# A change to a kernel

A Trainium2 kernel in raw Bass. Each change is traced through the code before it is run; then its result is given, and at the end why.

## The inputs

From the reference program:

~~~python
D_MODEL = 1024
BATCH = 1
SEQ = 256
DEPTH = 1
N_META = 16
BLOCK = 128
LEAD_PAD = BLOCK - N_META
SB_HEAD_DIM = 64
SB_WIDTH = D_MODEL // 2
SB_HEADS = SB_WIDTH // SB_HEAD_DIM
HG_HEAD_DIM = 128
HG_WIDTH = D_MODEL - SB_WIDTH
HG_HEADS = HG_WIDTH // HG_HEAD_DIM
MIX_WIDTH = SB_WIDTH + HG_WIDTH
IN_SPLITS = [SB_WIDTH, SB_WIDTH, SB_WIDTH, HG_WIDTH, HG_WIDTH, HG_WIDTH, HG_WIDTH]
IN_PROJ_WIDTH = sum(IN_SPLITS)
N_GROUPS = 4
EXPERTS_PER_GROUP = 8
N_EXPERTS = N_GROUPS * EXPERTS_PER_GROUP
TOP_K_IN_GROUP = 2
EXPERT_FF = D_MODEL // 2
MOE_BLOCK = 128
EPS = 1e-6
DEPTH_2 = 2
N_MEM = 256
HEAD_DIM = 64
MAIN_W = 3 * D_MODEL // 4
N_HEADS = MAIN_W // HEAD_DIM
MEM_HEADS = 4
MEM_W = D_MODEL - MAIN_W
MEM_HEAD_DIM = MEM_W // MEM_HEADS
MIX_W = MAIN_W + MEM_W
NSA_KV_HEADS = 1
NSA_KV_W = NSA_KV_HEADS * HEAD_DIM
CMP_LEN = 32
CMP_STRIDE = 16
CMP_HIDDEN = 4 * HEAD_DIM
SLC_BLOCK = 64
SLC_TOPK = 16
WINDOW = 512
NSA_Q_CHUNK = 64
FORCE_SCORE = 1.0e4
MOBA_BLOCK = 256
def setup_inputs(seed=0):
    out = dict(first_inputs(seed))
    for name, value in second_inputs(seed + 1).items():
        if name != "x":
            out[name + "_2"] = value
    return out
def setup_inputs(seed=0):
    import zlib
    import numpy as np
    out = dict(_drawn_inputs(seed))
    spreads = {}
    factors = {'hg_gain': 3.282,
     'g_ffn': 2.777,
     'b_router_group': 7.214,
     'b_router_expert': 6.059,
     'g_final': 2.701,
     'a_cmp_pe_k_2': 8.0,
     'a_cmp_w1_k_2': 3.085,
     'a_cmp_w2_k_2': 3.262,
     'a_cmp_pe_v_2': 6.098,
     'a_w_mem_kv_2': 2.828,
     'b_w_mem_kv_2': 2.88,
     'ffn_conv_b_2': 8.0}
    for name, (base, spread) in spreads.items():
        noise = np.random.default_rng([zlib.crc32(name.encode()), seed]).standard_normal(out[name].shape)
        drawn = base * np.exp(spread * noise) if base else spread * noise
        out[name] = jnp.asarray(drawn.astype(out[name].dtype))
    for name, factor in factors.items():
        out[name] = (out[name] * factor).astype(out[name].dtype)
    return out
~~~

## The kernel

This version passes the check below. Parts that the changes do not touch are left out, as marked.

~~~python
from contextlib import ExitStack
import concourse.bass as bass
import numpy as np
from concourse import mybir
F32 = mybir.dt.float32
BF16 = mybir.dt.bfloat16
U8 = mybir.dt.uint8
U32 = mybir.dt.uint32
I32 = mybir.dt.int32
ALU = mybir.AluOpType
ACT = mybir.ActivationFunctionType
AX = mybir.AxisListType
P = 128
T = 256
TB = T // P
D = 1024
KT = D // P
# ... lines 18 to 20 left out
RING = 6
HALF = 512
SB_HEADS, SB_D = 8, 64
HG_HEADS = 4
GROUPS, PER_GROUP = 4, 8
EXPERTS = GROUPS * PER_GROUP
FF_E = 512
HEADS, HD = 12, 64
PAIRS = HEADS // 2
MEM = 256
MEM_PAIRS = 2
SCALE = HD ** -0.5
CMP_LEN, CMP_STRIDE, CMP_HID = 32, 16, 256
N_CMP = (T - CMP_LEN) // CMP_STRIDE + 1
CMP_PAD = 16
BUCKETS, MAX_DIST = 32, 128
D_FF = 2816
FFT = D_FF // P
STEPS_F = FFT // 2
SLOTS = 64
PASSES = T // SLOTS
ALPHA = 4.0 ** 0.25
EPS, LN_EPS = 1e-6, 1e-5
# ... lines 44 to 49 stand in the diff
DIST_FWD = 512
FWD_ZERO = (CMP_PAD - 1) * CMP_STRIDE + CMP_LEN - 1
PACK = {"g_mix": (0, 8), "g_ffn": (8, 8), "lb": (16, 8), "sb_gain": (24, 4), "hg_gain": (28, 4),
        "pe_k": (32, 16), "pe_v": (48, 16), "conv_b": (64, 44), "g_final": (108, 8)}
PACK_ROWS = 116
CONV_ROWS = 3 * FFT
LAYER_PACK = {"ln1_g": (CONV_ROWS, 8), "ln1_b": (CONV_ROWS + 8, 8), "ln2_g": (CONV_ROWS + 16, 8), "ln2_b": (CONV_ROWS + 24, 8)}
LAYER_ROWS = CONV_ROWS + 32
def bucket_table():
    def rows(dist):
        n = np.maximum(dist, 0)
        half = BUCKETS // 2
        nf = np.maximum(n, 1).astype(np.float32)
        large = half + (np.log(nf / half) / np.float32(np.log(MAX_DIST / half)) * (BUCKETS - half)).astype(np.int32)
        bucket = np.where(n < half, n, np.minimum(large, BUCKETS - 1))
        out = np.zeros((BUCKETS + 1, len(dist)), np.float32)
        out[bucket, np.arange(len(dist))] = dist >= 0
        out[BUCKETS] = dist < 0
        return out
    return np.concatenate([rows(T - 1 - np.arange(DIST_REV)), rows(np.arange(DIST_FWD) - FWD_ZERO)], 1)
def ring_units():
    order = [("mem_kv_a", 0), ("mem_kv_b", 0)]
    order += [("w_in", c) for c in (4, 3, 5, 6, 0, 1, 2)]
# ... lines 73 to 86 left out
class Jobs:
    def __init__(self, banks):
        self.jobs, self.at, self.banks = [], {}, banks
    def add(self, name, engine, n):
        self.at[name] = len(self.jobs)
        self.jobs += [engine] * n
    def add_part(self, name, i, engine):
        self.at[name, i] = len(self.jobs)
        self.jobs.append(engine)
    def number(self, name, i=0):
        return self.at[name, i] if (name, i) in self.at else self.at[name] + i
    def bank(self, name, i=0):
# ... lines 99 to 102 left out
def first_block_order():
    return [("hgg", 0), ("kmT", 0), ("s0", 0), ("hgg", 1), ("k1T", 0), ("s1", 0),
            ("sbq", 0), ("level", 0), ("sbq", 1), ("level", 1), ("sbk", 0), ("level", 2), ("sbk", 1), ("level", 3),
            ("sbk", 2), ("level", 4), ("sbk", 3), ("level", 5), ("sbv", 0), ("level", 6), ("sbv", 1), ("level", 7),
            ("sbv", 2)]
def plan_jobs():
    j = Jobs(4)
    j.add("memT", "A", 4)
    j.add("mem_a", "A", 2)
    j.add("mem_b", "A", 2)
    j.add("pack", "A", 1)
    j.add("dist", "A", 2)
    j.add("aT", "V", KT)
    j.add("hgf", "A", 4)
    j.add("hgq", "A", 2)
    j.add("hgi", "A", 3)
    for what, i in first_block_order():
        if what in ("kmT", "s0", "k1T", "s1"):
            j.add(what, "V" if what == "s1" else "A", 1)
        elif what == "level":
            j.add(f"level{i}", "V", 2)
        else:
            j.add_part(what, i, "A")
    for i in range(16 + 2):
        if i < 16:
# ... lines 128 to 134 stand in the diff
    j.add("router", "V", 1)
    j.add("pos", "V", 1)
    j.add("cbT", "V", 1)
    j.add("xTa", "A", 3)
    j.add("xTa_last", "V", 1)
    j.add("a_q", "A", 3)
    j.add("a_kv", "A", 2)
    j.add("a_v", "A", 1)
    j.add("cmp_h", "A", 1)
    j.add("cmp_hT", "A", 2)
    j.add("cmp_kv", "A", 1)
    j.add("cmp_l", "V", 2)
    j.add("a_qm", "A", 1)
    j.add("cmp_pT", "A", 2)
    j.add("a_out", "V", 4)
    j.add("xTf0", "A", 3)
    j.add("xTf0_last", "V", 1)
    j.add("xTb", "A", 3)
    j.add("xTb_last", "V", 1)
    j.add("b_k", "A", 3)
    j.add("b_v", "A", 4)
    j.add("b_q", "A", 3)
    j.add("b_qm", "A", 1)
    j.add("b_out", "V", 4)
    j.add("xTf1", "A", 3)
    j.add("xTf1_last", "V", 1)
# ... lines 161 to 173 left out
def build(nc, x, meta_tokens, lb_logits, g_mix, w_in, sb_gain, hg_gain, w_out, g_ffn, w_router_group,
# ... lines 175 to 183 left out
    with ExitStack() as ctx:
        def sb(name, shape, dt=F32):
            return ctx.enter_context(nc.sbuf_tensor(name, shape, dt))
        def sem(name):
            return ctx.enter_context(nc.semaphore(name))
        bank = [ctx.enter_context(nc.psum_tensor(f"bank{i}", [P, HALF], F32)) for i in range(8)]
        ring = sb("ring", [P, RING, UNIT])
        X = sb("X", [P, TB, D])
        R = sb("R", [P, TB, D])
        XT = sb("XT", [P, KT, S1])
        rowvec = sb("rowvec", [P, 2, D])
# ... lines 195 to 198 left out
        zeros = sb("zeros", [P, HALF], BF16)
# ... lines 200 to 223 left out
        logf = take(4 * S1, 4, S1)
# ... lines 225 to 229 left out
        lev = [take(4 * T, 4, T) for _ in range(2)]
        at_score = used[0]
        score = take(8 * P, 8, P)
        at_hgi = used[0]
        hgi = take(3 * HALF, 3, HALF)
        hgg = take(2 * HALF, 2, HALF)
        S0 = take(HALF)
        S1t = take(HALF)
# ... lines 238 to 241 left out
        meta = arena[0:META, at_beta:at_beta + D]
        pack = view(at_score, 3 * P, 3, P)
        junk = view(at_lev, D)
        zm = [view(at_lev + 4 * T + i * S1, S1) for i in range(2)]
        rflat = R[:, :, :].rearrange("p a b -> p (a b)")
# ... lines 247 to 250 left out
        sbv = vflat[:, 0:3 * HALF].rearrange("p (a b) -> p a b", b=HALF)
        kT_rows = vflat[:, 3 * HALF:4 * HALF]
# ... lines 253 to 268 left out
        turned_sb = [take(HALF) for _ in range(2)]
        hidden_T = [v[:, 0:256] for v in turned_sb]
        give = [v[:, 256:HALF] for v in turned_sb]
        gated = take(TB * 4 * SLOTS, TB, 4 * SLOTS)
        yrow = [take(HALF) for _ in range(2)]
# ... lines 274 to 291 left out
        mixT = XT[:, :, 0:T]
        memT = XT[:, :, 0:MEM]
# ... lines 294 to 303 left out
        job_done = sem("job_done")
        emptied_a, emptied_v = sem("emptied_a"), sem("emptied_v")
# ... lines 306 to 308 left out
        stat_ready = sem("stat_ready")
        lbound_ready = sem("lbound_ready")
        hg_sig, hg_f, hg_log, hg_q = sem("hg_sig"), sem("hg_f"), sem("hg_log"), sem("hg_q")
        hg_arg, hg_exp, hg_fac = sem("hg_arg"), sem("hg_exp"), sem("hg_fac")
        z_ready, sig_ready, w_ready, wT_ready, sb_out = (sem("z_ready"), sem("sig_ready"), sem("w_ready"),
                                                        sem("wT_ready"), sem("sb_out"))
        wT_used = sem("wT_used")
# ... lines 316 to 349 left out
        def to_fill(pe, name, i=0):
            n = jobs.number(name, i)
            if n >= jobs.banks:
                engine, count = jobs.emptied(n - jobs.banks)
                pe.wait_ge(emptied[engine], count)
            return bank[n % jobs.banks]
        def filled(engine, name, i=0):
            n = jobs.number(name, i)
            engine.wait_ge(job_done, n + 1)
            return bank[n % jobs.banks]
        def wait_emptied(engine, name, i=0):
            who, count = jobs.emptied(jobs.number(name, i))
            engine.wait_ge(emptied[who], count)
# ... lines 363 to 368 left out
            def step(instruction):
                count[0] += 1
                instruction.then_inc(semaphore, 1)
                engine.wait_ge(semaphore, count[0])
# ... lines 373 to 386 left out
        def sm(at, n):
            return small[:, at:at + n]
# ... lines 389 to 394 left out
        def _(sp):
# ... lines 396 to 425 left out
            def wait_read(n):
                what, c = units[n]
                if (what, c) in last_job:
                    sp.wait_ge(job_done, jobs.number(*last_job[what, c]) + 1)
# ... lines 430 to 435 left out
            def load(n):
# ... lines 437 to 445 left out
                elif what[:-1] == "ffn_out":
                    rows = slice(c * 4 * P, min((c + 1) * 4 * P, D_FF))
# ... lines 448 to 457 left out
            sp.dma_start(R[:, :, :], mem_2[0].rearrange("(b p) d -> p b d", p=P)).then_inc(in_mem, 16)
            load(0)
            sp.dma_start(X[:, :, :], x[0].rearrange("(b p) d -> p b d", p=P)).then_inc(in_x, 16)
# ... lines 461 to 492 left out
            with sp.Fori(1, EXPERTS // 2) as i:
                for u in range(6):
                    n = base + u
                    w = (w_expert_gate, w_expert_up, w_expert_down)[u % 3]
                    rows = w.shape[2]
                    src = w[0].rearrange("e k n -> (e k) n")[bass.ds(i * (2 * rows) + (u // 3) * rows, rows), :]
# ... lines 499 to 503 left out
            with sp.If(more > 0):
                for k in ("gate", "up", "down"):
                    sp.wait_ge(moe[k], EXPERTS)
                with sp.Fori(0, more) as p:
                    with sp.Fori(0, EXPERTS // 2) as i:
                        sp.wait_ge(ov["done"], p * EXPERTS + i * 2 + 1)
                        for u in range(6):
                            w = (w_expert_gate, w_expert_up, w_expert_down)[u % 3]
                            rows = w.shape[2]
                            src = kmaj(w[0].rearrange("e k n -> (e k) n")[bass.ds(i * (2 * rows) + (u // 3) * rows, rows), :])
# ... lines 514 to 517 left out
            for tb in range(TB):
                sp.wait_ge(ln_done, 8 + tb)
                sp.dma_start(out[0, tb * P:(tb + 1) * P, :], X[:, tb, :]).then_inc(stored, 16)
            sp.wait_ge(stored, 16 * TB)
        @block.tensor
        def _(pe):
            def transposes(name, i, pairs):
                out_bank = to_fill(pe, name, i)
                for (rows, at, n), src in pairs:
                    last = pe.transpose(out_bank[0:rows, at:at + n], src, ident[0:n, 0:n])
                last.then_inc(job_done, 1)
            def product(dst, pairs):
                for k, (lhsT, rhs) in enumerate(pairs):
                    last = pe.matmul(dst, lhsT, rhs, start=k == 0, stop=k == len(pairs) - 1)
                return last
            def to_cols(name, rows, tiles=KT):
                for j in range(tiles // 2):
                    transposes(name, j, [((P, r * T + tb * P, P), rows[:, tb, (2 * j + r) * P:(2 * j + r + 1) * P])
                                         for r in range(2) for tb in range(TB)])
            def normed_to_cols(name, before):
                for tb in range(TB):
                    pe.wait_ge(normed, before + tb + 1)
                    for j in range(2):
                        transposes(*((name + "_last", 0) if (tb, j) == (1, 1) else (name, 2 * tb + j)), [((P, r * P, P), X[:, tb, (4 * j + r) * P:(4 * j + r + 1) * P]) for r in range(4)])
# ... lines 542 to 546 left out
            to_cols("memT", R)
            wait_emptied(pe, "memT", 3)
            for key, name in (("mem_kv_a", "mem_a"), ("mem_kv_b", "mem_b")):
                w = wait_weights(pe, (key, 0)).rearrange("p (k n) -> p k n", n=HALF)
                b = to_fill(pe, name, 0)
                for m in range(2):
                    last = product(b[:, m * MEM:(m + 1) * MEM], [(w[:, k, m * P:(m + 1) * P], memT[:, k, :]) for k in range(KT)])
                last.then_inc(job_done, 1)
                b = to_fill(pe, name, 1)
                for m in range(2):
                    last = product(b[:, m * MEM:(m + 1) * MEM], [(memT[:, k, m * P:(m + 1) * P], w[:, k, MEM:2 * MEM]) for k in range(KT)])
                last.then_inc(job_done, 1)
# ... lines 559 to 564 left out
            for i, (at, n) in enumerate(((0, DIST_REV), (DIST_REV, DIST_FWD))):
                b = to_fill(pe, "dist", i)
                pe.matmul(b[0:HEADS, 0:n], dist_rel, dist_sb[:, at:at + n], start=True, stop=True).then_inc(job_done, 1)
            pe.wait_ge(rows_ready, 1)
            wait_emptied(pe, "mem_b", 1)
            for k in range(KT):
                cut = slice(k * P, (k + 1) * P)
                transposes("aT", k, [((P, 0, META), meta[:, cut])] + [((P, META + tb * P, P), R[:, tb, cut]) for tb in range(TB)])
            for k in range(KT):
                wait_emptied(pe, "aT", k)
            def w_in_unit(c):
                return wait_weights(pe, ("w_in", c)).rearrange("p (k n) -> p k n", n=HALF)
            def cols_job(name, i, c, wide):
                w = w_in_unit(c)
                b = to_fill(pe, name, i)
                for r in range(1 if wide else 2):
                    m, n, src = (i, S1, slice(0, S1)) if wide else (2 * i + r, T, slice(META, S1))
                    last = product(b[:, r * T:r * T + n], [(w[:, k, m * P:(m + 1) * P], XT[:, k, src]) for k in range(KT)])
                last.then_inc(job_done, 1)
            def rows_job(name, i, c):
                w = w_in_unit(c)
                b = to_fill(pe, name, i)
                at, n = ((META, P), (META + P, P), (0, META))[i]
                product(b[0:n, :], [(XT[:, k, at:at + n], w[:, k, :]) for k in range(KT)]).then_inc(job_done, 1)
# ... lines 589 to 592 left out
            for i in range(3):
                rows_job("hgi", i, 5)
            def meta_keys():
                pe.wait_ge(hg_fac, 1)
                b = to_fill(pe, "kmT")
                for h in range(HG_HEADS):
                    last = pe.transpose(b[0:META, h * P:(h + 1) * P], fmeta[:, h, :], ident[:, :])
                last.then_inc(job_done, 1)
            def meta_state():
                b = to_fill(pe, "s0")
                wait_emptied(pe, "kmT")
                for h in range(HG_HEADS):
                    cut = slice(h * P, (h + 1) * P)
                    last = pe.matmul(b[:, cut], kT_rows[0:META, cut], hgi[0:META, 2, cut], start=True, stop=True)
                last.then_inc(job_done, 1)
            def block_keys():
                pe.wait_ge(hg_fac, 2)
                b = to_fill(pe, "k1T")
                for h in range(HG_HEADS):
                    last = pe.transpose(b[:, h * P:(h + 1) * P], lev[1][:, h, 0:P], ident[:, :])
                last.then_inc(job_done, 1)
            def block_state():
                b = to_fill(pe, "s1")
                wait_emptied(pe, "k1T")
                for h in range(HG_HEADS):
                    cut = slice(h * P, (h + 1) * P)
                    last = pe.matmul(b[:, cut], kT_rows[:, cut], hgi[:, 0, cut], start=True, stop=True)
                last.then_inc(job_done, 1)
            def level_products(level):
                if level < 7:
                    pe.wait_ge(hg_fac, level + 3)
                for i in range(2):
                    b = to_fill(pe, f"level{level}", i)
                    for c in range(4):
                        h, tb = (4 * i + c) // 2, c % 2
                        cut = slice(tb * P, (tb + 1) * P)
                        if level < 7:
                            left = right = lev[level % 2][:, h, cut]
                        else:
                            left, right = hgk[:, h, META + tb * P:META + (tb + 1) * P], hgq[:, h, cut]
                        last = pe.matmul(b[:, c * P:(c + 1) * P], left, right, start=True, stop=True)
                    last.then_inc(job_done, 1)
            for what, i in first_block_order():
# ... lines 636 to 649 left out
                elif what == "hgg":
                    rows_job("hgg", i, 6)
                elif what == "sbv":
                    rows_job("sbv", i, 2)
            def sb_unit(i):
                tb, h = divmod(i, SB_HEADS)
                return tb, h, META + (tb + 1) * P, slice(SB_D * (h % 2), SB_D * (h % 2) + SB_D)
            def sb_scores(i):
                tb, h, w, half = sb_unit(i)
                b = to_fill(pe, f"z{i}")
                pe.matmul(b[:, 0:w], sbq[half, h // 2, tb * P:(tb + 1) * P], sbk[half, h // 2, 0:w],
                          start=True, stop=True).then_inc(job_done, 1)
            def sb_transpose(i):
                tb, h, w, half = sb_unit(i)
                pe.wait_ge(w_ready, i + 1)
                src = beta[i % 2]
                b = to_fill(pe, f"wT{i}")
                last = pe.transpose(b[0:META, 0:P], src[:, 0:META], ident[:, :])
                for k in range(tb + 1):
                    last = pe.transpose(b[:, (k + 1) * P:(k + 2) * P], src[:, META + k * P:META + (k + 1) * P], ident[:, :])
                last.then_inc(job_done, 1)
            def sb_values(i):
                tb, h, w, half = sb_unit(i)
                wait_emptied(pe, f"wT{i}")
                dst = bank[4 + tb][:, h * SB_D:(h + 1) * SB_D]
                cut = slice(h * SB_D, (h + 1) * SB_D)
# ... lines 676 to 681 stand in the diff
                if 2 <= i < 18:
# ... lines 683 to 697 stand in the diff
                for tb in range(TB):
                    for n, key in enumerate(keys):
                        w = wait_weights(pe, key).rearrange("p (k n) -> p k n", n=HALF)
                        b = to_fill(pe, name, 2 * tb + n)
                        product(b[:, :], [(lhs[:, k, tb * P:(tb + 1) * P], w[:, k, :]) for k in range(KT)]).then_inc(job_done, 1)
            wait_emptied(pe, "mT", 3)
            rows_from("w_out", [("w_out", 0), ("w_out", 1)], mixT)
            pe.wait_ge(rows_ready, 3)
            to_cols("x2T", R)
            wait_emptied(pe, "x2T", 3)
            pe.wait_ge(in_small, 16 * 6)
            b = to_fill(pe, "router")
            for tb in range(TB):
                last = product(b[:, tb * 64:tb * 64 + 36], [(XT[:, k, tb * P:(tb + 1) * P], w_router[:, k, :]) for k in range(KT)])
            last.then_inc(job_done, 1)
            pe.wait_ge(gate_ready, 1)
            b = to_fill(pe, "pos")
            sel = [sm(650 + EXPERTS * tb, EXPERTS) for tb in range(TB)]
            everyone = ones[:, 0:P]
            product(b[:, 0:EXPERTS], [(tri[:, :], sel[0])])
            product(b[:, EXPERTS:2 * EXPERTS], [(everyone, sel[0]), (tri[:, :], sel[1])])
            product(b[:, 2 * EXPERTS:3 * EXPERTS], [(everyone, sel[0]), (everyone, sel[1])]).then_inc(job_done, 1)
            pe.wait_ge(tables_in, 16 * 3)
            b = to_fill(pe, "cbT")
# ... lines 722 to 725 left out
            last.then_inc(job_done, 1)
            for name in ("router", "pos", "cbT"):
                wait_emptied(pe, name)
            def clear_y():
                for y in range(4):
                    pe.matmul(bank[4 + y][:, :], zeros[:, 0:P], zeros[:, :], start=True, stop=False)
            def down(hidden, w, first_block=None):
                for tb in range(TB):
                    for n in range(2):
                        for q in range(2):
                            last = pe.matmul(bank[4 + 2 * tb + n][:, :], hidden[:, q, tb * P:(tb + 1) * P],
                                             w[:, q, n * HALF:(n + 1) * HALF], start=False, stop=first_block is not None and q == 1)
# ... lines 738 to 740 left out
            def up(bank_at, tiles):
                for ab, weights_of in enumerate(tiles):
                    last = product(bank[bank_at][:, ab * T:(ab + 1) * T],
                                   [(weights_of(k), XT[:, k, 0:T]) for k in range(KT)])
                return last
            base = first_unit["moe"]
            def gather(i):
                for k in range(KT):
                    dst = bank[2 + k // 4][:, (k % 4) * P:(k % 4 + 1) * P]
                    last = product(dst, [(R[:, tb, k * P:(k + 1) * P], pair_pick(tb, i)) for tb in range(TB)])
                return last
            def halves(e, at, w):
                for k in range(KT):
                    for j in range(2):
                        last = pe.matmul(bank[e % 2][64 * j:64 * j + 64, at:at + 256], xg_tile(e % 2, k),
                                         w[:, k, 256 * j:256 * j + 256], start=k == 0, stop=k == KT - 1)
                return last
            def turn(e):
                for q in range(2):
                    pe.transpose(bank[e % 2][:, q * P:(q + 1) * P], hid[e % 2][:, q * P:(q + 1) * P], ident[:, :])
                for tb in range(TB):
                    last = pe.transpose(bank[e % 2][:, 256 + tb * P:256 + (tb + 1) * P], gated[:, tb, e % 2 * P:(e % 2 + 1) * P], ident[:, :])
                return last
            def outputs(e, w):
                for f in range(4):
                    j, q = divmod(f, 2)
                    lhsT = hidden_T[e % 2][:, q * P + 64 * j:q * P + 64 * j + 64]
                    for n in range(2):
                        last = pe.matmul(bank[e % 2][64 * n:64 * n + 64, :], lhsT, w[:, f, n * HALF:(n + 1) * HALF],
                                         start=f == 0, stop=f == 3)
                return last
            def combine(e, start=False):
                for tb in range(TB):
                    for n in range(2):
                        half = slice(64 * n, 64 * n + 64)
                        last = pe.matmul(bank[4 + 2 * tb + n][:, :], give[e % 2][half, tb * P:(tb + 1) * P], yrow[e % 2][half, :],
                                         start=start, stop=False)
                return last
            def weights_of(e, which):
                n = base + 3 * e + which
                return ring[:, n % RING, :].rearrange("p (k n) -> p k n", n=D if which == 2 else HALF)
# ... lines 782 to 859 left out
            for y in range(4):
                last = pe.matmul(bank[4 + y][:, :], zeros[:, 0:P], zeros[:, :], start=False, stop=True)
            last.then_inc(sums_ready, 1)
            attention = [0]
            def attend(layer):
                mine = [u for u, key in enumerate(att) if key[0] == layer]
                def scores(u):
# ... lines 867 to 870 left out
                    for seg in range(2):
                        r = h % 2 if kind == "nsa" else seg
                        half = slice(64 * r, 64 * r + 64)
# ... lines 874 to 877 left out
                        dst = bank[u % 4][:, seg * w:(seg + 1) * w] if kind == "nsa" else bank[2 * (u % 2) + seg][:, 0:w]
# ... lines 879 to 939 left out
            def tiles(name, job, w_of_tiles):
# ... lines 941 to 943 left out
                last.then_inc(job_done, 1)
# ... lines 945 to 948 left out
            twice(b, T, a_cols(832, 64)).then_inc(job_done, 1)
            b = to_fill(pe, "a_kv", 1)
            twice(b, 0, a_cols(896, 64))
            twice(b, T, a_cols(1024, 64)).then_inc(job_done, 1)
# ... lines 953 to 955 left out
            last.then_inc(job_done, 1)
# ... lines 957 to 963 left out
            last.then_inc(job_done, 1)
            wait_emptied(pe, "cmp_h")
            for kv in range(2):
                b = to_fill(pe, "cmp_hT", kv)
                rows = slice(32 * kv, 32 * kv + N_CMP)
                for m in range(2):
                    last = pe.transpose(b[:, m * CMP_PAD:m * CMP_PAD + N_CMP], hrow[rows, m * P:(m + 1) * P], ident[rows, rows])
                last.then_inc(job_done, 1)
# ... lines 972 to 978 left out
            last.then_inc(job_done, 1)
            wait_emptied(pe, "cmp_kv")
            for tb in range(TB):
# ... lines 982 to 985 left out
                last.then_inc(job_done, 1)
            tiles("a_qm", 0, [a_cols(1188 + r * P, P) for r in range(2)])
            pe.wait_ge(cmp_x, 2)
            for j, n in enumerate((2, 1)):
# ... lines 990 to 994 left out
                last.then_inc(job_done, 1)
# ... lines 996 to 1033 left out
            wk = [wait_weights(pe, ("kv", c)).rearrange("p (k n) -> p k n", n=HALF) for c in range(3)]
# ... lines 1035 to 1038 left out
            for i, (tb, at, n) in enumerate([(tb, at, n) for at, n in ((768, 256), (1024, 512)) for tb in range(TB)]):
                b = to_fill(pe, "b_v", i)
                product(b[:, 0:n], [(XT[:, k, tb * P:(tb + 1) * P], kv_cols(at, n)(k)) for k in range(KT)]).then_inc(job_done, 1)
            wq = [wait_weights(pe, ("b_in", c)).rearrange("p (k n) -> p k n", n=HALF) for c in range(2)]
# ... lines 1043 to 1056 left out
        def _(act):
# ... lines 1058 to 1070 left out
            act.wait_ge(stat_ready, 1)
# ... lines 1072 to 1089 left out
            act.activation(logf[:, :, :], logf[:, :, :], ACT.Ln).then_inc(hg_log, 1)
# ... lines 1091 to 1118 left out
            def sb_sigmoids(i):
                w = META + (i // SB_HEADS + 1) * P
                wait_emptied(act, f"z{i}")
                if i >= 2:
                    act.wait_ge(w_ready, i - 1)
                    act.wait_ge(job_done, jobs.number(f"wT{i - 2}") + 1)
                act.activation(beta[i % 2][:, 0:w], zm[i % 2][:, 0:w], ACT.Sigmoid)
                act.activation(keep[i % 2][:, 0:w], zm[i % 2][:, 0:w], ACT.Sigmoid, scale=-1.0).then_inc(sig_ready, 1)
            def sb_transposed(i):
                tb = i // SB_HEADS
                b = filled(act, f"wT{i}")
                if i >= 2:
                    act.wait_ge(wT_used, i - 1)
# ... lines 1132 to 1138 left out
            act.wait_ge(stat_ready, 2)
# ... lines 1140 to 1152 left out
            act.wait_ge(stat_ready, 3)
# ... lines 1154 to 1197 left out
            for tb in range(TB):
                act.wait_ge(y_used, tb + 1)
                act.activation(R[:, tb, :], X[:, tb, :], ACT.Square, accum_out=sm(10 + tb, 1)).then_inc(sq_ready, 1)
            for tb in range(TB):
                act.wait_ge(stat_ready, 4 + tb)
# ... lines 1203 to 1249 left out
            for j, n in enumerate((2, 1)):
                empty("cmp_pT", j, (pcT[:, 2 * j:2 * j + n, :], lambda b, n=n: b[:, 0:n * T].rearrange("p (a t) -> p a t", t=T), ACT.Copy))
            def attend(layer):
                mine = [u for u, key in enumerate(att) if key[0] == layer]
# ... lines 1254 to 1260 left out
                def trans(u):
# ... lines 1262 to 1265 left out
                    act.activation(pT[u % 2][:, 0:n], bank[4 + u % 2][:, 0:n], ACT.Copy).then_inc(at_tc, 1)
# ... lines 1267 to 1272 left out
            def norm_root(k):
                for tb in range(TB):
                    act.wait_ge(stat_ready, 6 + 2 * k + tb)
                    act.activation(sm(600 + tb, 1), sm(600 + tb, 1), ACT.Sqrt).then_inc(sq_ready, 1)
            def ffn(layer):
# ... lines 1278 to 1280 left out
                def gelu_step(j, k):
                    for q in range(2):
# ... lines 1283 to 1285 left out
                        act.activation(work[(2 * j + q) % 4], bank[2 * (j % 2) + q][:, 0:T], ACT.Identity,
# ... lines 1287 to 1305 left out
            for i, (tb, at, n) in enumerate([(tb, at, n) for at, n in ((0, 256), (256, 512)) for tb in range(TB)]):
# ... lines 1307 to 1316 left out
        def _(dve):
            step = chained(dve, dve_step)
            tt, ts, stt = dve.tensor_tensor, dve.tensor_scalar, dve.scalar_tensor_tensor
            def emptied_self():
                dve.wait_ge(emptied_v, emptied_self.count)
            emptied_self.count = 0
            def count_emptied(instruction):
                emptied_self.count += 1
                instruction.then_inc(emptied_v, 1)
            dve.memset(arena[BUCKETS:BUCKETS + 1, at_hgi + 900:at_hgi + 900 + HEADS], NEG).then_inc(dist_ready, 1)
            dve.wait_ge(sq_ready, 1)
            step(ts(sm(3, 2), sm(0, 2), 1.0 / D, EPS, ALU.mult, ALU.add))
            ts(small[0:META, 5:6], small[0:META, 2:3], 1.0 / D, EPS, ALU.mult, ALU.add).then_inc(stat_ready, 1)
            dve.wait_ge(sq_ready, 2)
            step(dve.reciprocal(sm(3, 3), sm(3, 3)))
            dve.wait_ge(job_done, jobs.number("memT", 3) + 1)
            ts(meta, meta, small[0:META, 5:6], None, ALU.mult)
            for tb in range(TB):
                last = ts(R[:, tb, :], X[:, tb, :], sm(3 + tb, 1), None, ALU.mult)
# ... lines 1336 to 1341 left out
            for k in range(KT):
                b = filled(dve, "aT", k)
                at = PACK["g_mix"][0] + k
                count_emptied(ts(XT[:, k, :], b[:, 0:S1], cols[:, at:at + 1], None, ALU.mult))
# ... lines 1346 to 1349 left out
            step(ts(sm(20, 4), sm(16, 4), -1.0, 1.0, ALU.mult, ALU.add))
            for h in range(HG_HEADS):
                wait_emptied(dve, "hgf", h)
                ts(logf[:, h, :], logf[:, h, :], sm(20 + h, 1), sm(16 + h, 1), ALU.mult, ALU.add)
                last = ts(hgk[:, h, :], hgk[:, h, :], sm(20 + h, 1), None, ALU.mult)
# ... lines 1355 to 1357 left out
            for h in range(HG_HEADS):
                dve.tensor_tensor_scan(bmeta[:, h, :], ones[:, 0:META], logf[:, h, 0:META], 0.0, ALU.mult, ALU.add)
                for c in range(TB):
                    last = dve.tensor_tensor_scan(bcum[:, h, c * P:(c + 1) * P], ones[:, 0:P],
                                                  logf[:, h, META + c * P:META + (c + 1) * P], 0.0, ALU.mult, ALU.add)
            step(last)
            tt(fmeta[:, :, :], bmeta[:, :, META - 1:META].broadcast_to([P, 4, META]), bmeta[:, :, :], ALU.subtract).then_inc(hg_arg, 1)
            tt(lev[1][:, :, 0:P], bcum[:, :, P - 1:P].broadcast_to([P, 4, P]), bcum[:, :, 0:P], ALU.subtract).then_inc(hg_arg, 1)
# ... lines 1366 to 1371 left out
            def level_args(level):
                half = P >> (level + 1)
                left, right = flat_sides(bcum[:, :, :], half)
                to_left, to_right = flat_sides(lev[level % 2][:, :, :], half)
                shape = list(left.shape)
                ref = left[:, :, half - 1:half].broadcast_to(shape)
                tt(to_left, ref, left, ALU.subtract)
                tt(to_right, right, ref, ALU.subtract).then_inc(hg_arg, 1)
            def level_factors(level):
                half = P >> (level + 1)
                dve.wait_ge(hg_exp, level + 3)
                to_left, to_right = sides(lev[level % 2][:, :, :], half)
                tt(to_left, to_left, sides(hgk[:, :, META:S1], half)[0], ALU.mult)
                tt(to_right, to_right, sides(hgq[:, :, :], half)[1], ALU.mult).then_inc(hg_fac, 1)
            def level_scores(level):
                for i in range(2):
                    b = filled(dve, f"level{level}", i)
                    count_emptied(dve.copy_predicated(score[:, 4 * i:4 * i + 4, :],
                                                      level_mask[:, level:level + 1, :].broadcast_to([P, 4, P]),
                                                      b[:, :].rearrange("p (a t) -> p a t", t=P)))
            dve.wait_ge(hg_exp, 1)
            tt(fmeta[:, :, :], fmeta[:, :, :], hgk[:, :, 0:META], ALU.mult).then_inc(hg_fac, 1)
            level_args(0)
            dve.wait_ge(hg_exp, 2)
            tt(lev[1][:, :, 0:P], lev[1][:, :, 0:P], hgk[:, :, META:META + P], ALU.mult).then_inc(hg_fac, 1)
            wait_emptied(dve, "hgq", 1)
            b = filled(dve, "s1")
            wait_emptied(dve, "s0")
            dve.wait_ge(hg_q, 1)
            for h in range(HG_HEADS):
                cut = slice(h * P, (h + 1) * P)
                last = stt(S1t[:, cut], S0[:, cut], sm(24 + h, 1), b[:, cut], ALU.mult, ALU.add)
            count_emptied(last)
            dve.wait_ge(mask_ready, 1)
            for level in range(7):
                if level < 6:
                    if level == 0:
                        dve.wait_ge(job_done, jobs.number("k1T") + 1)
                    else:
                        dve.wait_ge(job_done, jobs.number(f"level{level - 1}", 1) + 1)
                    level_args(level + 1)
                level_factors(level)
                if level >= 1:
                    level_scores(level - 1)
                    emptied_self()
            level_scores(6)
            emptied_self()
            level_scores(7)
            dve.wait_ge(job_done, jobs.number("level6", 1) + 1)
            dve.tensor_copy(lev[0][:, :, :], bcum[:, :, :]).then_inc(hg_arg, 1)
            dve.wait_ge(hg_exp, 10)
            tt(lev[0][:, :, :], lev[0][:, :, :], hgq[:, :, :], ALU.mult).then_inc(hg_fac, 1)
            def sb_masked(i):
                tb = i // SB_HEADS
                w = META + (tb + 1) * P
                b = filled(dve, f"z{i}")
                count_emptied(stt(zm[i % 2][:, 0:w], b[:, 0:w], SCALE, sbmask[:, tb, 0:w], ALU.mult, ALU.add))
            def sb_shares(i):
                tb = i // SB_HEADS
                w = META + (tb + 1) * P
                if i % SB_HEADS < 2:
                    step(dve.memset(keep[i % 2][:, w:w + 1], 1.0))
# ... lines 1434 to 1439 stand in the diff
                    if i >= 2:
                        dve.wait_ge(w_ready, i - 1)
# ... lines 1442 to 1477 stand in the diff
                    for n in range(2):
                        b = filled(dve, name, 2 * tb + n)
                        v = X[:, tb, n * HALF:(n + 1) * HALF]
                        count_emptied(stt(v, v, scale, b[:, :], ALU.mult, ALU.add))
                emptied_self()
            def rms(at, k):
                dve.wait_ge(sq_ready, k + 1)
                ts(sm(at + 2, 2), sm(at, 2), 1.0 / D, EPS, ALU.mult, ALU.add).then_inc(stat_ready, 1)
                dve.wait_ge(sq_ready, k + 2)
                step(dve.reciprocal(sm(at + 2, 2), sm(at + 2, 2)))
            add_rows("w_out", 1.0)
            rms(6, 3)
            for tb in range(TB):
                last = ts(R[:, tb, :], X[:, tb, :], sm(8 + tb, 1), None, ALU.mult)
            last.then_inc(rows_ready, 1)
            per_tb = lambda v: v.rearrange("p (b n) -> p b n", b=TB)
            dve.wait_ge(in_small, 16 * 6)
            b = filled(dve, "router")
            rl = per_tb(sm(650, 72))
            count_emptied(tt(rl, per_tb(b[:, 0:128])[:, :, 0:36], bias36[:, :].unsqueeze(1).broadcast_to([P, TB, 36]), ALU.add))
            emptied_self()
            wide = lambda v, n: v.unsqueeze(2).broadcast_to([P, TB, n])
            iota = lambda n: sm(900, n).unsqueeze(1).broadcast_to([P, TB, n])
            def first_best(dst, src, best, n, scratch, index):
                step(tt(per_tb(scratch), src, wide(best, n), ALU.is_lt))
                step(stt(per_tb(scratch), per_tb(scratch), 100.0, iota(n), ALU.mult, ALU.add))
                step(dve.tensor_reduce(index, per_tb(scratch), axis=AX.X, op=ALU.min))
                step(tt(dst, iota(n), wide(index, n), ALU.is_equal))
            step(dve.reduce_max(sm(722, 2), rl[:, :, 0:GROUPS], axis=AX.X))
            tt(per_tb(sm(200, 8)), rl[:, :, 0:GROUPS], wide(sm(722, 2), GROUPS), ALU.subtract).then_inc(router_arg, 1)
            first_best(per_tb(sm(736, 8)), rl[:, :, 0:GROUPS], sm(722, 2), GROUPS, sm(726, 8), sm(734, 2))
            step(ts(sm(736, 8), sm(736, 8), -1.0, -NEG, ALU.add, ALU.mult))
            el = sm(744, 64).rearrange("p (b g e) -> p b g e", b=TB, g=GROUPS)
            for tb in range(TB):
                last = tt(el[:, tb], rl[:, tb, GROUPS:36].rearrange("p (g e) -> p g e", g=GROUPS),
                          sm(736 + 4 * tb, 4).unsqueeze(2).broadcast_to([P, GROUPS, PER_GROUP]), ALU.add)
            step(last)
            elf = per_tb(sm(744, 64))
            step(dve.reduce_max(sm(808, 2), elf, axis=AX.X))
# ... lines 1517 to 1519 left out
            step(dve.reduce_max(sm(812, 2), elf, axis=AX.X))
# ... lines 1521 to 1523 left out
            step(dve.reduce_sum(sm(816, 2), per_tb(sm(200, 8)), axis=AX.X))
            step(dve.reciprocal(sm(816, 2), sm(816, 2)))
            dve.wait_ge(router_exp, 2)
            step(ts(sm(870, 2), sm(240, 2), 1.0, None, ALU.add))
# ... lines 1528 to 1531 left out
            b = filled(dve, "pos")
            pos = sm(744, 64)
            count_emptied(dve.tensor_copy(sm(744, 96), b[:, 0:96]))
            emptied_self()
            step(dve.reduce_max(sm(840, 1), sm(808, 32), axis=AX.X))
            step(ts(sm(841, 1), sm(840, 1), SLOTS + 0.5, None, ALU.is_ge))
# ... lines 1538 to 1540 left out
            step(ts(pos, pos, 1.0, None, ALU.add))
            step(tt(pos, pos, sm(650, 64), ALU.mult))
            step(ts(pos, pos, -1.0, None, ALU.add))
            def picks(experts):
                at = slice(experts.start * SLOTS, experts.stop * SLOTS)
                n = experts.stop - experts.start
                for tb in range(TB):
                    last = tt(pick[:, tb, at].rearrange("p (e s) -> p e s", s=SLOTS),
                              sm(900, SLOTS).unsqueeze(1).broadcast_to([P, n, SLOTS]),
                              pos[:, tb * EXPERTS + experts.start:tb * EXPERTS + experts.stop].unsqueeze(2).broadcast_to([P, n, SLOTS]),
                              ALU.is_equal)
                return last
            picks(slice(0, 2)).then_inc(moe["picks"], 1)
            picks(slice(2, EXPERTS)).then_inc(moe["picks"], 1)
            weight = sm(200, 64)
            for tb in range(TB):
                last = ts(sm(200 + EXPERTS * tb, EXPERTS), sm(64 + EXPERTS * tb, EXPERTS), sm(870 + tb, 1), None, ALU.mult)
# ... lines 1558 to 1562 left out
            b = filled(dve, "cbT")
            count_emptied(dve.tensor_copy(cbias[:, :, :].rearrange("p a b -> p (a b)"), b[:, 0:2 * HEADS * CMP_PAD]))
            gains = cols[:, PACK["g_ffn"][0]:PACK["g_ffn"][0] + KT]
            def take_gathered(j):
                dst = xg[:, :, :].rearrange("p r (k s) -> p k r s", s=SLOTS)
                for r in range(2):
                    last = tt(dst[:, 4 * j:4 * j + 4, r, :],
                              bank[2 + j][:, :].rearrange("p (k r s) -> p k r s", r=2, s=SLOTS)[:, :, r, :],
                              gains[:, 4 * j:4 * j + 4].unsqueeze(2).broadcast_to([P, 4, SLOTS]), ALU.mult)
                return last
            def hidden(e):
                return tt(hid[e % 2], gact[e % 2], bank[e % 2][:, 256:512], ALU.mult)
            def row(e):
                return dve.tensor_copy(yrow[e % 2], bank[e % 2][:, :])
            def gates_of(i):
                for tb in range(TB):
                    last = tt(gated[:, tb, :].rearrange("p (r c s) -> p r c s", r=2, c=2),
                              pair_pick(tb, i).rearrange("p (r s) -> p r s", r=2).unsqueeze(2).broadcast_to([P, 2, 2, SLOTS]),
                              weight[:, bass.ds(i * 2 + tb * EXPERTS, 2)].unsqueeze(2).unsqueeze(3).broadcast_to([P, 2, 2, SLOTS]),
# ... lines 1582 to 1619 left out
            with dve.If(more > 0):
                dve.memset(sm(860, 1), 0.0).then_inc(ov["done"], 1)
                with dve.Fori(0, more) as p:
                    dve.wait_ge(ov["done"], p * EXPERTS + 1)
                    ts(pos, pos, -float(SLOTS), None, ALU.add).then_inc(ov_places, 1)
                    dve.wait_ge(ov_places, p + 1)
                    picks(slice(0, EXPERTS)).then_inc(ov["picks"], 1)
# ... lines 1627 to 1642 left out
            def empty_last(name, columns):
                b = filled(dve, name + "_last")
                gain, bias = columns
                for r in range(4):
                    k = 4 + r
                    dst, src = XT[:, k, P:2 * P], b[:, r * P:(r + 1) * P]
                    if bias is None:
                        last = ts(dst, src, cols[:, gain + k:gain + k + 1], None, ALU.mult)
                    else:
                        last = ts(dst, src, cols[:, gain + k:gain + k + 1], cols[:, bias + k:bias + k + 1], ALU.mult, ALU.add)
                count_emptied(last)
            for tb in range(TB):
                for n in range(2):
                    v = X[:, tb, n * HALF:(n + 1) * HALF]
                    last = tt(v, v, bank[4 + 2 * tb + n][:, :], ALU.add)
                last.then_inc(y_used, 1)
            for tb in range(TB):
                dve.wait_ge(sq_ready, 6 + tb)
                ts(sm(12 + tb, 1), sm(10 + tb, 1), 1.0 / D, EPS, ALU.mult, ALU.add).then_inc(stat_ready, 1)
            for tb in range(TB):
                dve.wait_ge(sq_ready, 8 + tb)
                step(dve.reciprocal(sm(12 + tb, 1), sm(12 + tb, 1)))
                ts(X[:, tb, :], X[:, tb, :], sm(12 + tb, 1), None, ALU.mult).then_inc(normed, 1)
# ... lines 1666 to 1679 left out
            for tb in range(TB):
# ... lines 1681 to 1686 left out
                tt(heads(lc), heads(lc), sm(564, HEADS).unsqueeze(2).broadcast_to([P, HEADS, CMP_PAD]), ALU.subtract).then_inc(cmp_e, 1)
# ... lines 1688 to 1694 left out
                tt(pc[:, tb, :].rearrange("p (h n) -> p h n", n=32)[:, :, 0:CMP_PAD], heads(lc),
                   sm(576, HEADS).unsqueeze(2).broadcast_to([P, HEADS, CMP_PAD]), ALU.mult).then_inc(cmp_x, 1)
                dve.wait_ge(cmp_x, tb + 1)
            def attend(layer):
                mine = [u for u, key in enumerate(att) if key[0] == layer]
                def biased(u):
# ... lines 1701 to 1705 left out
                    if kind == "nsa":
                        dve.wait_ge(at_l, done)
                        stt(logit[u % LOGITS][:, :, 0:w], bank[u % 4][:, 0:2 * w].rearrange("p (s n) -> p s n", s=2), SCALE,
                            btab[:, h, T - w:T].unsqueeze(1).broadcast_to([P, 2, w]), ALU.mult, ALU.add).then_inc(at_m, 1)
# ... lines 1710 to 1730 left out
                def outputs(u):
# ... lines 1732 to 1737 left out
                    dve.tensor_copy(mixT[:, k, :], bank[6 + g % 2][:, 0:T]).then_inc(at_oc, 1)
# ... lines 1739 to 1746 left out
            def layer_norm(k, add, turned=None):
# ... lines 1748 to 1758 left out
                for tb in range(TB):
# ... lines 1760 to 1764 left out
                    ts(root(tb), sm(629 + 2 * tb, 1), LN_EPS, None, ALU.add).then_inc(stat_ready, 1)
# ... lines 1766 to 1777 left out
                def add(tb, n):
                    b = filled(dve, name, 2 * tb + n)
                    v = X[:, tb, n * HALF:(n + 1) * HALF]
                    count_emptied(stt(v, v, ALPHA, b[:, :], ALU.mult, ALU.add))
                    emptied_self()
                return add
            def add_y(name):
                def add(tb, n):
                    if tb == 0:
                        dve.wait_ge(phase_sems[name]["first"], 1)
                    else:
                        dve.wait_ge(phase_sems[name]["used"], STEPS_F)
                    v = X[:, tb, n * HALF:(n + 1) * HALF]
                    step(stt(v, v, ALPHA, bank[4 + 2 * tb + n][:, :], ALU.mult, ALU.add))
                return add
            def ffn(layer):
# ... lines 1794 to 1796 left out
                def conv_step(j, k):
# ... lines 1798 to 1804 left out
                    for q in range(2):
# ... lines 1806 to 1808 left out
                        tt(hb[j % 2][:, q, :], work[(2 * j + q) % 4], bank[2 * (j % 2) + q][:, T:2 * T], ALU.mult).then_inc(ph["hidden"], 1)
# ... lines 1810 to 1824 left out
        def _(pool):
# ... lines 1826 to 1852 left out
            pool.memset(score[:, :, :], 0.0).then_inc(mask_ready, 1)
# ... lines 1854 to 1861 left out
            pool.wait_ge(job_done, jobs.number("aT", KT - 1) + 1)
# ... lines 1863 to 1867 left out
            pool.wait_ge(job_done, jobs.number("mT", 3) + 1)
# ... lines 1869 to 1885 left out
            def attend(layer):
                for u in [u for u, key in enumerate(att) if key[0] == layer]:
# ... lines 1888 to 1890 left out
                    pool.tensor_tensor(v, v, sm(544 + 8 * (u % LOGITS), 2).unsqueeze(2).broadcast_to([P, 2, w]), ALU.mult).then_inc(at_p, 1)
# ... lines 1892 to 1921 left out
~~~

## The check

Each version is built for the chip and then run in the instruction-level simulator with its race detector on. The run must end, and the outputs must be finite and agree with the reference within bounds. A version can fail by a data race, a semaphore race, a deadlock, NaN or inf, wrong values, a read of memory that it has not written, or a refusal by the build. The simulator fills memory that was never written with NaN and refuses most reads of bytes that still belong to an earlier tile.

## Change 1, to the kernel above

~~~diff
--- before.py
+++ after.py
@@ -44,6 +44,7 @@
 NEG = -1e30
 TINY = 1e-30
 ARENA = 13700
+HG_OUT = (4, 8)
 LOGITS = 4
 A_CUTS = (0, 512, 960, 1444)
 DIST_REV = 384
@@ -128,7 +129,8 @@
             j.add(f"z{i}", "V", 1)
         if i >= 2:
             j.add(f"wT{i - 2}", "A", 1)
-    j.add("ohg", "V", 2)
+        if i in HG_OUT:
+            j.add_part("ohg", HG_OUT.index(i), "V")
     j.add("mT", "A", 4)
     j.add("w_out", "V", 4)
     j.add("x2T", "A", 4)
@@ -676,6 +678,15 @@
                 wT = wTs[i % 2]
                 product(dst, [(wT[0:META, 0:P], sbv[0:META, 2, cut])] +
                         [(wT[:, (k + 1) * P:(k + 2) * P], sbv[:, k, cut]) for k in range(tb + 1)]).then_inc(wT_used, 1)
+            def hg_outputs(tb):
+                pe.wait_ge(hg_fac, 10)
+                b = to_fill(pe, "ohg", tb)
+                state = (S0, S1t)[tb]
+                for h in range(HG_HEADS):
+                    cut = slice(h * P, (h + 1) * P)
+                    last = product(b[:, cut], [(score[:, 2 * h + tb, :], hgi[:, tb, cut]),
+                                               (lev[0][:, h, tb * P:(tb + 1) * P], state[:, cut])])
+                last.then_inc(job_done, 1)
             for i in range(16 + 3):
                 if i < 16:
                     sb_scores(i)
@@ -683,15 +694,8 @@
                     sb_transpose(i - 2)
                 if i >= 3:
                     sb_values(i - 3)
-            pe.wait_ge(hg_fac, 10)
-            for tb in range(TB):
-                b = to_fill(pe, "ohg", tb)
-                state = (S0, S1t)[tb]
-                for h in range(HG_HEADS):
-                    cut = slice(h * P, (h + 1) * P)
-                    last = product(b[:, cut], [(score[:, 2 * h + tb, :], hgi[:, tb, cut]),
-                                               (lev[0][:, h, tb * P:(tb + 1) * P], state[:, cut])])
-                last.then_inc(job_done, 1)
+                if i in HG_OUT:
+                    hg_outputs(HG_OUT.index(i))
             pe.wait_ge(rows_ready, 2)
             to_cols("mT", R)
             def rows_from(name, keys, lhs):
@@ -1434,6 +1438,29 @@
                 dve.wait_ge(sig_ready, i + 1)
                 step(dve.tensor_tensor_scan(zm[i % 2][:, w - 1::-1], keep[i % 2][:, w:0:-1], ones[:, 0:w], 1.0, ALU.mult, ALU.mult))
                 tt(beta[i % 2][:, 0:w], beta[i % 2][:, 0:w], zm[i % 2][:, 0:w], ALU.mult).then_inc(w_ready, 1)
+            waiting = XT[:, :, :].rearrange("p k t -> p (k t)")[:, 0:4 * HALF].rearrange("p (a n) -> p a n", n=HALF)
+            squares = logf[:, :, :].rearrange("p a b -> p (a b)")[:, 0:HALF]
+            head_parts = ((SB_HEADS, SB_D, 30), (HG_HEADS, P, 38))
+            def heads_arrived(part, tb):
+                n, d, at = head_parts[part]
+                rows = waiting[:, 2 * tb + part, :]
+                if part == 1:
+                    b = filled(dve, "ohg", tb)
+                    wait_emptied(dve, "sbv", 2)
+                    count_emptied(dve.tensor_copy(rows, b[:, :]))
+                    emptied_self()
+                else:
+                    dve.wait_ge(wT_used, SB_HEADS * (tb + 1))
+                    step(dve.tensor_copy(rows, bank[4 + tb][:, :]))
+                step(tt(squares, rows, rows, ALU.mult))
+                ms = sm(at + 12 * tb, n)
+                step(dve.reduce_sum(ms, squares.rearrange("p (h d) -> p h d", d=d), axis=AX.X))
+                last = ts(ms, ms, 1.0 / d, EPS, ALU.mult, ALU.add)
+                if part == 1:
+                    step(last)
+                    last = tt(rows, rows, hgg[:, tb, :], ALU.mult)
+                return last
+            wait_emptied(dve, "hgg", 1)
             dve.wait_ge(mask_ready, 3)
             for i in range(17):
                 if i < 16:
@@ -1442,36 +1469,18 @@
                     sb_masked(i)
                 if i >= 1:
                     sb_shares(i - 1)
-            dve.wait_ge(wT_used, 16)
-            for tb in range(TB):
-                last = dve.tensor_copy(R[:, tb, 0:HALF], bank[4 + tb][:, :])
-            last.then_inc(sb_out, 1)
-            for tb in range(TB):
-                b = filled(dve, "ohg", tb)
-                count_emptied(dve.tensor_copy(R[:, tb, HALF:D], b[:, :]))
-            emptied_self()
-            for tb in range(TB):
-                last = tt(lev[tb][:, :, :].rearrange("p a b -> p (a b)"), R[:, tb, :], R[:, tb, :], ALU.mult)
-            step(last)
-            for tb in range(TB):
-                sq = lev[tb][:, :, :].rearrange("p a b -> p (a b)")
-                dve.reduce_sum(sm(30 + 12 * tb, 8), sq[:, 0:HALF].rearrange("p (h d) -> p h d", d=SB_D), axis=AX.X)
-                last = dve.reduce_sum(sm(38 + 12 * tb, 4), sq[:, HALF:D].rearrange("p (h d) -> p h d", d=P), axis=AX.X)
-            step(last)
-            for tb in range(TB):
-                ts(sm(30 + 12 * tb, 8), sm(30 + 12 * tb, 8), 1.0 / SB_D, EPS, ALU.mult, ALU.add)
-                last = ts(sm(38 + 12 * tb, 4), sm(38 + 12 * tb, 4), 1.0 / P, EPS, ALU.mult, ALU.add)
-            last.then_inc(stat_ready, 1)
+                if i - 1 in HG_OUT:
+                    step(heads_arrived(1, HG_OUT.index(i - 1)))
+                if i == 12:
+                    step(heads_arrived(0, 0))
+            heads_arrived(0, 1).then_inc(stat_ready, 1)
             dve.wait_ge(sq_ready, 3)
             step(dve.reciprocal(sm(30, 24), sm(30, 24)))
-            wait_emptied(dve, "hgg", 1)
-            for tb in range(TB):
-                for at, n, d, r in ((0, SB_HEADS, SB_D, 30), (HALF, HG_HEADS, P, 38)):
-                    v = R[:, tb, at:at + HALF].rearrange("p (h d) -> p h d", d=d)
-                    last = tt(v, v, sm(r + 12 * tb, n).unsqueeze(2).broadcast_to([P, n, d]), ALU.mult)
-            step(last)
-            for tb in range(TB):
-                last = tt(R[:, tb, HALF:D], R[:, tb, HALF:D], hgg[:, tb, :], ALU.mult)
+            for part, (n, d, at) in enumerate(head_parts):
+                for tb in range(TB):
+                    split = lambda v: v.rearrange("p (h d) -> p h d", d=d)
+                    last = tt(split(R[:, tb, part * HALF:(part + 1) * HALF]), split(waiting[:, 2 * tb + part, :]),
+                              sm(at + 12 * tb, n).unsqueeze(2).broadcast_to([P, n, d]), ALU.mult)
             last.then_inc(rows_ready, 1)
             def add_rows(name, scale):
                 for tb in range(TB):
~~~

### Trace

1. Hunks in order.
   - The constant `HG_OUT = (4, 8)` is added.
   - `plan_jobs`: the two contiguous "ohg" V jobs become parts placed inside the z/wT loop, at i=4 and i=8, after `z{i}` and `wT{i-2}`.
   - PE: the new `hg_outputs(tb)` (the old body, waiting on `hg_fac` 10) is called at the end of trips 4 and 8. The old tail block is removed.
   - DVE: the new `waiting` (on XT), `squares` (on logf) and `heads_arrived` are added, and `wait_emptied(dve, "hgg", 1)` moves earlier.
   - DVE loop: ohg is emptied when `i - 1 in HG_OUT`, bank 4 at i=12, and bank 5 after the loop. The `sb_out` increment disappears. In this hunk the DVE writes R only in the final scaling.

2. Does the PE issue order match the plan? Plan trip 4 is z4, wT2, ohg0, and trip 5 is z5, wT3. PE trip 4 runs `sb_scores(4)`, `sb_transpose(2)`, `sb_values(1)`, `hg_outputs(0)`. `sb_values` takes no job number. Trip 8 runs z8, wT6, values 5, ohg1. The orders agree, so `job_done` thresholds name the right jobs.

3. Numbering around ohg0, with z4 = n: z3 = n-2, wT1 = n-1, z4 = n, wT2 = n+1, ohg0 = n+2, z5 = n+3, wT3 = n+4, z6 = n+5, wT4 = n+6. `Jobs(4)` gives four banks, so ohg0 refills z3's bank, z5 refills wT1's, wT3 refills z4's, z6 refills wT2's, and wT4 refills ohg0's.

4. Does the DVE empty V jobs in plan order? `to_fill` waits with `engine, count = jobs.emptied(n - jobs.banks)` on one counter per engine. The body of `emptied` is among the left-out lines. The counter `emptied_v` rises by one per `count_emptied`, so a count can only be the position of the job among V jobs in the list.
   - With c for z4, the plan gives ohg0 = c+1 and z5 = c+2.
   - DVE trip 4 does `sb_masked(4)`, which raises the counter to c, then `sb_shares(3)`. Here i-1 = 3 is not in HG_OUT.
   - DVE trip 5 does `sb_masked(5)`, which raises it to c+1, then `sb_shares(4)`. Now i-1 = 4, so `heads_arrived(1, 0)` raises it to c+2.
   - The real order is z5 then ohg0, while the plan has ohg0 then z5. The two counts are exchanged.

5. Who relies on the exchanged counts?
   - ACT's `sb_sigmoids(5)` has `wait_emptied(act, "z5")`, threshold c+2. It now also waits for the ohg0 copy. That copy precedes `sb_shares(5)` on the DVE and needs only `job_done` of ohg0, `sbv` 2 emptied and earlier work. This is late, but no cycle forms.
   - PE's `to_fill(pe, "wT4")` waits for ohg0 at c+1, which the z5 increment already meets while ohg0 still sits in its bank.

6. Does another wait hold wT4 until ohg0 is copied? In trip 6 PE does z6, whose bank wait is wT2 on the ACT counter, and then `sb_transpose(4)`, with `pe.wait_ge(w_ready, i + 1)`, that is w_ready ≥ 5.
   - The fifth w_ready comes from the last instruction of `sb_shares(4)`, the one directly before `heads_arrived(1, 0)` on the DVE.
   - In trip 5 `sb_values(2)` waits only for ACT to empty wT2, and wT3 waits for z4 at c and w_ready 4.
   - After w_ready 5, PE may write `b[0:META, 0:P]` and later columns, while the DVE runs `dve.tensor_copy(rows, b[:, :])` on the whole bank. Nothing orders the pair. The Trainium skill's PSUM page says that a TensorE write and a VectorE access on one bank and quadrant must be kept apart by a semaphore, since the hardware does not arbitrate.

7. Does the second output repeat it? The plan has z8, wT6, ohg1, z9. DVE trip 9 empties z9 before ohg1. wT8 refills ohg1's bank in trip 10, after w_ready 9 from `sb_shares(8)`, which again stands just before the copy. The exchange repeats.

8. Inputs of the early `hg_outputs`. `hg_fac` reaches 10 with the final multiply into lev[0], before the sb loop on the DVE, and the score writes precede it there. `zm` starts at `at_lev + 4 * T`, which is lev[1], so lev[0] survives. hgi, S0 and S1t have no printed later writer in this stretch. These operands close.

9. Is XT free for `waiting`? Its flat extent is 4·512 = 2048 elements of KT·S1 = 8·272 = 2176, so it fits. The last printed reader of XT in this stretch is `rows_job("sbv", 2, 2)`. `wait_emptied(dve, "sbv", 2)` stands before the first copy, and completing that emptying implies the product was done. The transposed mT result overwrites XT only after `rows_ready` 2, which the last scaling raises.

10. `squares` reuses 512 of logf's 4·272 = 1088 columns, after the scans that read logf. Whether another name aliases logf is left out. The statistics columns are 30–37, 38–41, 42–49 and 50–53, which is exactly `sm(30, 24)`. Chained steps order copy, square, sum and scale. The last `ts` raises `stat_ready` once, to 2 as before.

11. Banks 4 and 5: the wait `wT_used` ≥ 8 at DVE i=12 is met by `sb_values(0..7)`, the last of them in PE trip 10. That trip needs w_ready up to 9 only, so no hang arises. The later values write bank 5, not bank 4. After the loop, 16 covers bank 5.

12. The lost `sb_out` increment: no printed line waits on it, and a waiter in left-out lines cannot be judged. The removed `wT_used` 16 wait returns inside `heads_arrived(0, 1)`.

13. Ranking: the exchanged V order, first at ohg0, leaves the wT4 transposes unordered against the DVE copy of ohg0. It is met in trip 6 on every schedule, since the ordering edge is absent whatever the timing, and it precedes any wrong value it might cause. The forecast is a data race on that PSUM bank.

Verdict before the run: it fails with a data race (chance of passing: 6 in 100).

### Result

The version failed with a data race.

~~~text
PsumBankConflict: PSUM bank conflict (core 0): PE WRITE(bank3) and the earlier DVE READ(bank3) both use PSUM bank 3, partitions 0-31, and nothing orders them: the earlier instruction is DVE instruction #115 and engine PE is only synchronized with DVE instructions through #114.
Prior Instruction I-4990 : DVE TensorCopy wait:S[emptied_a]>=34 out=[dt.float32@XT_set+512:[[2176, 128], [1, 512]]] in=[dt.float32@bank3_set:[[512, 128], [1, 512]]]  update:S[emptied_v]++1
Current Instruction I-889 :  PE Matmult wait:S[emptied_v]>=31 out=[dt.float32@bank3_set:[[512, 16], [1, 128]]] in=[dt.float32@ident_set:[[128, 128], [1, 128]], dt.float32@arena_set+12096:[[13700, 128], [1, 16]]] start_tensor_calc=True stop_tensor_calc=True is_transpose=True tile_size=(128, 32) tile_position=(0, 0) 
~~~

## Trying a fix

Steps 4 to 6 found this. The message's bank3 read with `emptied_a` >= 34 is the DVE copy of ohg0; the PE transpose waiting for `emptied_v` >= 31 is wT4, whose threshold the z5 increment already meets. Both ohg outputs must be emptied before the next z.

~~~diff
--- before.py
+++ after.py
@@ -1470,6 +1470,6 @@
                 if i >= 1:
                     sb_shares(i - 1)
-                if i - 1 in HG_OUT:
-                    step(heads_arrived(1, HG_OUT.index(i - 1)))
+                if i in HG_OUT:
+                    step(heads_arrived(1, HG_OUT.index(i)))
                 if i == 12:
                     step(heads_arrived(0, 0))
~~~

The DVE now empties z4, ohg0, z5 and z8, ohg1, z9, as planned, so each `emptied_v` threshold names its own job and wT4 and wT8 wait for the copies. PE reaches ohg0 with w_ready 3 and z3 emptied, both earlier on the DVE, so no cycle appears. The remaining risk is a left-out waiter on `sb_out` or a left-out alias of `logf`; both look unlikely. Chance of passing: 84 in 100.

The patched version passed the check.

The check found no unordered access in the patched version, which was not run on a chip. It cures the fault: the copies of both outputs now stand in planned order, and the change keeps its early outputs. It gives up that `sb_masked(5)` and `sb_shares(4)`, and the same pair at z9, could run ahead of the copy. The second output's exchange was never run alone. The try's remark on `sb_out` and `logf` was a guess at left-out lines.

## Why change 1 failed

A count on one semaphore shared by an engine's jobs covers a job only if that job is among the ones the engine has emptied by that count, as it always is when the engine keeps plan order; this follows from `to_fill`, `count_emptied` and the plan. Before the change both "ohg" jobs stood after every z job in the plan, and the DVE emptied them after its loop, so the two orders agreed.

A chip is exposed too: the Trainium skill's PSUM page says a TensorE write and a VectorE read on one bank and quadrant at the same time raise `PSUM_COLLISION`, and that the colliding read mostly gets wrong data. The overlap itself was not run there.

The trace in hindsight. The forecast of a data race was right. Steps 4 and 6 decided it. The V jobs ahead of ohg0 are 8 aT, 1 s1, 16 level and z0 to z4, so c is 30 and the plan puts ohg0 at 31.

Step 10 has one false phrase, "Chained steps order copy, square, sum and scale": for part 1 the copy is ordered by `emptied_self()`, not by `step`. The conclusion there stands.

Step 4 rested on the left-out body of `emptied`, and the message's threshold confirms its reading. Step 5's absence of a cycle also leaned on ACT's left-out loop. The patched version settles the doubts over the logf alias and `sb_out` for the checker. The repeat at ohg1 in step 7 did not show in a run; the patched version removes it by the same lines.

To carry over. When a job is moved inside a loop over banks whose release is counted on one semaphore per engine, list that engine's planned jobs beside its real emptying order for the trips around the move. If two are exchanged, look for any other wait that still orders the refill after the late reader.
